# A change to a kernel

A Trainium2 kernel in raw Bass. Each change is traced through the code before it is run; then its result is given, and at the end why.

## The inputs

From the reference program:

~~~python
D_MODEL = 1024
BATCH = 1
SEQ = 128
DEPTH = 1
DEC_BATCH = 1
DEC_SEQ = 1024
PAST_LEN = 128
F32 = jnp.float32
GRID_W = 64
EPS = 1e-6
NEG = -1e30
M_HEADS = 4
M_WIDTH = D_MODEL // 2
M_DH = M_WIDTH // M_HEADS
M_CHUNK = 64
A_HEADS = 8
A_KV = 2
A_REP = A_HEADS // A_KV
A_DH = (D_MODEL // 2) // A_HEADS
WINDOW = 128
BLOCK = 128
ROPE_BASE = 10000.0
IN_SIZES = (M_WIDTH, M_WIDTH, M_WIDTH, M_WIDTH, 4 * M_HEADS, A_HEADS * A_DH, A_KV * A_DH, A_KV * A_DH)
IN_COLS = 4 * M_WIDTH + 4 * M_HEADS + (A_HEADS + 2 * A_KV) * A_DH
N_KEYS = 128
N_EXPERTS = N_KEYS * N_KEYS
P_HEADS = 8
P_DKEY = 256
P_HALF = P_DKEY // 2
P_TOPK = 16
P_TOKBLK = 128
kernel_name = 'hybrid_mlstm_swa_peer_diffusion_step'
_drawn_inputs = setup_inputs
def setup_inputs(seed: int = 0) -> dict:
    key = jax.random.key(seed)
    ks = jax.random.split(key, 28)
    def nrm(k, shape, s=1.0):
        return (s * jax.random.normal(k, shape)).astype(F32)
    gate_base = jnp.tile(jnp.repeat(jnp.array([0.0, 3.0], F32), M_HEADS), 2)
    return {
        'x_prompt': nrm(ks[0], (BATCH, SEQ, D_MODEL)),
        'x_sample': nrm(ks[1], (DEC_BATCH, DEC_SEQ, D_MODEL)),
        'c': nrm(ks[2], (DEC_BATCH, D_MODEL)),
        'cache_attn_k': nrm(ks[3], (DEC_BATCH, DEPTH, PAST_LEN, A_KV, A_DH)),
        'cache_attn_v': nrm(ks[4], (DEC_BATCH, DEPTH, PAST_LEN, A_KV, A_DH)),
        'state_mlstm_C': nrm(ks[5], (DEC_BATCH, DEPTH, 2, M_HEADS, M_DH, M_DH)),
        'state_mlstm_n': nrm(ks[6], (DEC_BATCH, DEPTH, 2, M_HEADS, M_DH)),
        'state_mlstm_m': nrm(ks[7], (DEC_BATCH, DEPTH, 2, M_HEADS)),
        'c_ctx': nrm(ks[8], (D_MODEL,)),
        'w_ada': nrm(ks[9], (DEPTH, D_MODEL, 6 * D_MODEL), D_MODEL ** -0.5),
        'b_ada': nrm(ks[10], (DEPTH, 6 * D_MODEL), 0.01),
        'norm1_g': 1.0 + nrm(ks[11], (DEPTH, D_MODEL), 0.05),
        'norm2_g': 1.0 + nrm(ks[12], (DEPTH, D_MODEL), 0.05),
        'w_in': nrm(ks[13], (DEPTH, D_MODEL, IN_COLS), D_MODEL ** -0.5),
        'b_gates': gate_base + nrm(ks[14], (DEPTH, 4 * M_HEADS), 0.5),
        'mh_norm_g': 1.0 + nrm(ks[15], (DEPTH, M_WIDTH), 0.05),
        'q_norm_g': 1.0 + nrm(ks[16], (DEPTH, A_DH), 0.05),
        'k_norm_g': 1.0 + nrm(ks[17], (DEPTH, A_DH), 0.05),
        'sink_logits': nrm(ks[18], (DEPTH, A_HEADS)),
        'w_out': nrm(ks[19], (DEPTH, D_MODEL, D_MODEL), D_MODEL ** -0.5),
        'peer_w_q': nrm(ks[20], (DEPTH, D_MODEL, P_HEADS * P_DKEY), D_MODEL ** -0.5),
        'peer_sub_a': nrm(ks[21], (DEPTH, N_KEYS, P_HALF), P_HALF ** -0.5),
        'peer_sub_b': nrm(ks[22], (DEPTH, N_KEYS, P_HALF), P_HALF ** -0.5),
        'peer_u': nrm(ks[23], (DEPTH, N_EXPERTS, D_MODEL), D_MODEL ** -0.5),
        'peer_v': nrm(ks[24], (DEPTH, N_EXPERTS, D_MODEL), P_HEADS ** -0.5),
    }
def setup_inputs(seed=0):
    import zlib
    import numpy as np
    out = dict(_drawn_inputs(seed))
    spreads = {}
    factors = {'state_mlstm_C': 5.638,
     'state_mlstm_n': 8.0,
     'state_mlstm_m': 8.0,
     'mh_norm_g': 3.198,
     'q_norm_g': 7.988,
     'sink_logits': 44.354}
    for name, (base, spread) in spreads.items():
        noise = np.random.default_rng([zlib.crc32(name.encode()), seed]).standard_normal(out[name].shape)
        drawn = base * np.exp(spread * noise) if base else spread * noise
        out[name] = __import__('jax').numpy.asarray(drawn.astype(out[name].dtype))
    for name, factor in factors.items():
        out[name] = (out[name] * factor).astype(out[name].dtype)
    return out
~~~

## The kernel

This version passes the check below. Parts that the changes do not touch are left out, as marked.

~~~python
from contextlib import ExitStack
from itertools import chain
import numpy as np
import concourse.bass as bass
from concourse import mybir
ALU = mybir.AluOpType
ACT = mybir.ActivationFunctionType
AX = mybir.AxisListType
F32 = mybir.dt.float32
U32 = mybir.dt.uint32
P = 128
D = 1024
# ... lines 13 to 28 left out
C1 = P + 1
# ... lines 30 to 46 left out
CELL = MW + MH * C1
# ... lines 48 to 182 left out
def gate_rows(dve, g, t, c, both=None):
# ... lines 184 to 212 left out
def cell_kv(g, x):
    g.kk.append(x[:, 0:MW].rearrange("p (h n) -> p h n", h=MH))
    g.v1.append(x[:, MW:CELL].rearrange("p (h n) -> p h n", h=MH))
def cell_buffers(g, ssb):
# ... lines 217 to 221 left out
    g.num2 = ssb("ml_num", [P, 2, MH, C1])
    g.den = [ssb(f"ml_den{d}", [P, MH]) for d in range(2)]
    g.cs2 = ssb("ml_c", [P, 2, MH, C1])
# ... lines 225 to 228 left out
    g.kk, g.v1 = [], []
# ... lines 230 to 254 left out
def weighted_keys(pool, g, i, d):
    return pool.tensor_tensor(g.kk[i], g.kk[i], g.cols[d][:, 3, :].unsqueeze(2).to_broadcast([P, MH, P]), ALU.mult)
# ... lines 257 to 281 left out
def project_in(nc, g, io):
# ... lines 283 to 286 left out
    with ExitStack() as ctx:
# ... lines 288 to 356 left out
        with nc.Block() as block:
# ... lines 358 to 433 left out
            def _(pool):
                pool.memset(gates[:], 0.0).then_inc(s_gz, 1)
                pool.memset(g.ends[:], 0.0).then_inc(s_gz, 1)
                pool.memset(kv_v[:, :, P:C1], 1.0).then_inc(s_gz, 1)
# ... lines 438 to 737 left out
def mix_and_experts(nc, g, io):
# ... lines 739 to 742 left out
    UNITS = 2 * TILES
    ML = 3 * UNITS
# ... lines 745 to 771 left out
        after = picks(t, i - 1) + pieces(parts(t)[i - 1][1])
# ... lines 773 to 804 left out
    def kv_next(u):
        for v in range(u + 1, UNITS):
# ... lines 807 to 841 left out
    with ExitStack() as ctx:
# ... lines 843 to 848 left out
        qkT, kk, v1, cols, ew, num, den = g.qkT, g.kk, g.v1, g.cols, g.ew, g.num, g.den
# ... lines 850 to 875 left out
        c0 = [x[:, 0:MH * C1].rearrange("p (h n) -> p h n", h=MH) for x in early]
# ... lines 877 to 924 left out
        R = [x[:].rearrange("p (h n) -> p h n", n=256) for x in (acc[1], qP[0], qP[1])]
# ... lines 926 to 931 left out
        s_gk = sem("ml_gk_ready")
# ... lines 933 to 938 left out
        s_t = sem("ml_inter_scaled")
        s_o = sem("ml_intra_done")
        s_n = sem("ml_num_ready")
        s_cd = sem("ml_c_done")
        s_cn = sem("ml_c_updated")
# ... lines 944 to 1015 left out
        with nc.Block() as block:
            @block.sync
            def _(sp):
# ... lines 1019 to 1111 left out
                def load_values(u, after):
                    t, d = divmod(u, 2)
                    sp.wait_ge(s_o, after * 2 + 2)
                    sp.wait_ge(s_cd, after * 2 + 2)
# ... lines 1116 to 1118 left out
                def mlstm():
                    for u in range(UNITS + 1):
# ... lines 1121 to 1124 left out
                        if 0 < u < UNITS - 1:
# ... lines 1126 to 1133 left out
                        if u in (1, 2):
# ... lines 1135 to 1137 left out
                            sp.wait_ge(s_cn, 4 * u)
                            sp.dma_start(io.new_c[d], cs[d]).then_inc(s_so[d], 16)
                            sp.dma_start(io.new_m[d], g.mx[32 * d:32 * d + MH, end:end + 1]).then_inc(s_so[d], 16)
                        if 2 <= u < UNITS - 2:
# ... lines 1142 to 1150 left out
                        sp.dma_start(gate2[:], g.gate_dram[COND + 1:COND + 1 + 1, :].to_broadcast([P, D])).then_inc(s_g2, 16)
                    if t and r == 12:
                        store_y(t - 1)
                    if t == STREAMED - 1 and r == WQ_AT:
                        sp.wait_ge(s_qd, NSIDE * STREAMED)
                        sp.wait_ge(s_x1o, TILES * 16)
                        for half in range(2):
                            part = slice(half * HALF, (half + 1) * HALF)
                            for k in range(KD):
                                sp.dma_start(w_q[:, k, part], io.w_q[k * P:(k + 1) * P, part]).then_inc(s_wqr[half], 16)
                sp.wait_ge(g.s_kv_out, 16 * TILES)
                sp.wait_ge(g.s_qkT_out, 16 * TILES)
                sp.wait_ge(g.s_aqT_out, 16 * TILES)
                load_head(0)
                for d in range(2):
                    sp.dma_start(c0[d], io.c0[d]).then_inc(s_so[d], 16)
                sp.dma_start(sink[:], io.sink).then_inc(s_small, 16)
                sp.dma_start(mhg[:], io.mh_g[0:1, :].rearrange("o (k p) -> p (o k)", p=P),
                             allow_slow_non_contiguous=True).then_inc(s_small, 16)
                load_h(0)
                sp.dma_start(x1[:], io.x[0]).then_inc(s_x, 16)
                drive(begin, pair, mixer, route, mlstm)
                load_x1(TILES - 1)
                for b in range(2):
                    hc = slice(b * 512, (b + 1) * 512)
                    sp.wait_ge(s_out, TILES + b)
                    sp.dma_start(io.y[TILES - 1][:, hc], h2r[(TILES - 1) % 2][0][:, hc]).then_inc(s_st, 16)
                for d in range(2):
                    sp.wait_ge(s_so[d], 48)
                sp.wait_ge(s_st, TILES * 16 + 16)
            @block.gpsimd
            def _(pool):
                c = Count(pool, s_pool)
                def mixer(t):
                    for k in range(SUBS):
                        if k == 4:
                            if t:
                                pool.wait_ge(s_hl, t * 32)
                                c.link(pool.tensor_tensor(hs, hs, hq[:], ALU.add))
                            else:
                                pool.wait_ge(s_hd, 2)
                                c.link(pool.tensor_tensor(hs, hd[0], hd[1], ALU.add))
                            pool.tensor_tensor(hq[:], hs, hs, ALU.mult).then_inc(s_hs, 1)
                        if k == 8:
                            pool.wait_ge(s_hr, t + 1)
                            pool.wait_ge(s_mo, t * 16 + 16)
                            hv = hs.rearrange("p (h n) -> p h n", h=MH)
                            c.link(pool.tensor_tensor(hv, hv, hr[:].unsqueeze(2).to_broadcast([P, MH, P]), ALU.mult))
                            pool.tensor_tensor(hs, hs, sg[:], ALU.mult).then_inc(s_mixm, 1)
                        yield
                def route(t):
                    for _ in range(steps_of(t)):
                        yield
                def fetch(n):
                    t, r = divmod(n, PAIRS)
                    for i, (first, heads) in enumerate(parts(t)):
                        if r == first * TOPK // NC:
                            pool.wait_ge(s_route, routed(t, i))
                    for cg in range(NC):
                        i = r * NC + cg
                        j = i % GROUP
                        pool.indirect_dma_start(out=ring[j][:], out_offset=None, in_=io.uv,
                                                in_offset=bass.IndirectOffsetOnAxis(ap=eidx[t % 2][:, i:i + 1], axis=0),
                                                ).then_inc(s_g[j], 16)
                def turn_rows(u):
                    t, d = divmod(u, 2)
                    ti = tiles(t)[d]
                    if u >= 4:
                        pool.wait_ge(s_col, u - 3)
                    pool.tensor_copy(g.rfix[d][:], g.rows[d][:, ti * P:ti * P + P]).then_inc(s_r, 1)
                def divided(u):
                    d = u % 2
                    if u >= 4:
                        pool.wait_ge(s_hst[d], 16 * (u // 2 - 1))
                    pool.wait_ge(s_den, u + 1)
                    pool.tensor_tensor(hd[d].rearrange("p (h n) -> p h n", h=MH), num[d][:, :, 0:P],
                                       den[d][:].unsqueeze(2).to_broadcast([P, MH, P]), ALU.mult).then_inc(s_hd, 1)
                def mlstm():
                    turn_rows(2)
                    for u in range(UNITS + 1):
# ... lines 1231 to 1237 stand in the diff
                            weighted_keys(pool, g, i, d).then_inc(s_gk, 1)
                        yield
                        if 2 <= u < UNITS:
                            pool.wait_ge(s_e, u - 1)
                            causal(pool, g, d).then_inc(s_em, 1)
                        if u:
                            divided(u - 1)
                        yield
                        yield
                def begin():
                    pool.wait_ge(s_hd, UNITS)
                    for d in range(2):
                        pool.wait_ge(s_hst[d], 16 * (TILES - 1))
                    for n in range(DEPTH):
                        fetch(n)
                def pair(t, r):
                    n = t * PAIRS + r
                    if n + DEPTH < TILES * PAIRS:
                        pool.wait_ge(s_acc, n + 1)
                        fetch(n + DEPTH)
                pool.iota(iota[:], pattern=[[1, TOPK]], base=0, channel_multiplier=0,
                          allow_small_or_imprecise_dtypes=True).then_inc(s_const, 1)
                drive(begin, pair, mixer, route, mlstm)
            @block.tensor
            def _(pe):
                def mixer(t):
                    def score(h):
                        if h < 2:
                            pe.wait_ge(s_x1, t * 2 - 1 + h)
                        if h >= 2:
                            pe.wait_ge(s_pT, heads_before(t, 2) + (h - 1))
                        grp = h // (AH // AKV)
                        half = slice(grp * ADH, (grp + 1) * ADH)
                        lhs = aq[half, h % (AH // AKV), :]
                        pe.matmul(ST[h % 2][:, 0:P], lhs, ckT[half, :], start=True, stop=True)
                        pe.matmul(ST[h % 2][:, P:4 * P], lhs, g.akT[half, t * P:t * P + 3 * P],
                                  start=True, stop=True).then_inc(s_sc, 1)
                    def turn(h):
                        pe.wait_ge(s_p, heads_before(t, 8) + (h + 1))
                        for j in range(4):
                            mm = pe.transpose(ST[h % 2][:, j * P:(j + 1) * P], s[h % 2][:, j * P:(j + 1) * P], g.ident[:])
                        mm.then_inc(s_pTp, 1)
                    def values(h):
                        pe.wait_ge(s_pT, heads_before(t, 2) + (h + 1))
                        if h == 0:
                            pe.wait_ge(s_mixa, t)
                        c0 = (h // (AH // AKV)) * ADH
                        for j in range(4):
                            rhs = cv[:, c0:c0 + ADH] if j == 0 else g.av[:, t + (j - 1), c0:c0 + ADH]
                            mm = pe.matmul(aP[:, h * ADH:(h + 1) * ADH], pT[h % 2][:, j * P:(j + 1) * P], rhs,
                                           start=(j == 0), stop=(j == 3))
                        mm.then_inc(s_pv, 1)
                    def context(k):
                        for b in range(2):
                            for j in range(AH // 2):
                                h = b * (AH // 2) + j
                                half = slice(b * ADH, (b + 1) * ADH)
                                cols_j = slice(j * P, (j + 1) * P)
                                if k == 0:
                                    mm = pe.matmul(ST[b][:, cols_j], aq[half, j, :], g.akT[half, P:2 * P],
                                                   start=True, stop=True)
                                    if j == AH // 2 - 1:
                                        mm.then_inc(s_sc, 1)
                                if k == 2:
                                    if j == 0:
                                        pe.wait_ge(s_p, (b + 1) * (AH // 2))
                                    mm = pe.transpose(ST[b][:, cols_j], s[b][:, cols_j], g.ident[:])
                                    if j == AH // 2 - 1:
                                        mm.then_inc(s_pTp, 1)
                                if k == 4:
                                    if h == 0:
                                        pe.wait_ge(s_pT, 2)
                                    mm = pe.matmul(aP[:, h * ADH:(h + 1) * ADH], pT[b][:, cols_j],
                                                   g.av[:, 1, b * ADH:(b + 1) * ADH], start=True, stop=True)
                                    if h == AH - 1:
                                        mm.then_inc(s_pv, 1)
                    def turn_all(src, done):
                        for k in range(KD):
                            mm = pe.transpose(ST[k // 4][:, (k % 4) * P:(k % 4 + 1) * P], src(k), g.ident[:])
                        mm.then_inc(done, 1)
# ... lines 1318 to 1359 left out
                            pe.wait_ge(s_wq[i], wq_base[i] + 16 * loads(m))
                            w = wq[i]
                        else:
                            pe.wait_ge(s_wqr[half], 16 * KD)
                            w = w_q[:, k, half * HALF:(half + 1) * HALF]
                        if k == 0 and half == 0:
                            pe.wait_ge(s_hTe, t * 2 + 2)
                        if k == 0 and half:
                            pe.wait_ge(s_h2a, (t + 1) * NC)
                            pe.wait_ge(s_h2d, (t + 1) * NC)
                        for b in range(2):
                            mm = pe.matmul(banks[half][b][:], hq2T[:, k, :], w[:, b * 512:(b + 1) * 512],
                                           start=(k == 0), stop=(k == KD - 1))
                        mm.then_inc(s_qd, 1)
                    def turn(half):
                        pe.wait_ge(s_qs, t * 2 + half + 1)
                        for j in range(8):
                            mm = pe.transpose(banks[half][j // 4][:, (j % 4) * P:(j % 4 + 1) * P], qs[:, j * P:(j + 1) * P], g.ident[:])
                        mm.then_inc(s_qt, 1)
                    def score(b):
                        if t == 0 and b == 0:
                            pe.wait_ge(s_keys, 64)
                        pe.wait_ge(s_qT, t * NG + b + 1)
                        if t * NG + b:
                            pe.wait_ge(s_cs, t * NG + b)
                        cc = cP if t else cP0
                        for j in range(4):
                            mm = pe.matmul(cc[:, j, :], qT[b % 2][:, j, :], subT[:, j % 2, :], start=True, stop=True)
                        mm.then_inc(s_c, 1)
                    def turn_x1():
                        pe.wait_ge(s_xn, t + 1)
                        if t:
                            pe.wait_ge(s_qT, t * NG)
                        for j in range(KD):
                            mm = pe.transpose(qq[j // 4][:, (j % 4) * P:(j % 4 + 1) * P], qs[:, j * P:(j + 1) * P], g.ident[:])
                        mm.then_inc(s_xT, 1)
                    def rows(cg):
                        pe.wait_ge(s_qT, t * NG + NG // 2)
                        if cg:
                            pe.wait_ge(s_h2a, t * NC + cg)
                            pe.wait_ge(s_h2d, t * NC + cg)
                        for j in range(KD):
                            for half in range(NC):
                                mm = pe.matmul(qq[j // 4][half * TOKS:(half + 1) * TOKS, (j % 4) * P:(j % 4 + 1) * P],
                                               hq2T[:, j, cg * TOKS:(cg + 1) * TOKS], g.ident[:], start=True, stop=True)
                        mm.then_inc(s_h2p, 1)
                    for k in range(steps_of(t)):
                        if k == TURN - 1:
                            turn_x1()
                        half, j = query_at(t, k)
                        if half is not None:
                            if j < KD:
                                query(half, j)
                            if j == 8:
                                turn(half)
                            if j == 9:
                                score(2 * half)
                            if j == 10:
                                score(2 * half + 1)
                        if ROWS <= k < ROWS + NC:
                            rows(k - ROWS)
                        yield
                def columns(u):
                    t, d = divmod(u, 2)
                    pe.wait_ge(s_r, u - 1)
                    if u >= 3:
                        pe.wait_ge(s_cols, u - 2)
                    if u == FIRST:
                        pe.matmul(misc[:, 2 * P:2 * P + 2 * MH * TILES], g.ones[:],
                                  ends[:].rearrange("p r h t -> p (r h t)"), start=True, stop=True)
                    gate_columns(pe, g, misc, d, tiles(t)[d], u < FIRST).then_inc(s_col, 1)
                def mlstm():
                    for u in range(UNITS + 1):
                        if u == UNITS:
                            yield
                            yield
                            yield
                            break
                        t, d = divmod(u, 2)
                        yield
# ... lines 1440 to 1446 stand in the diff
                            for j in range(2):
                                h = 2 * p + j
                                if t:
                                    mm = pe.matmul(R[p][:, j, 0:C1], qkT[d][:, h, :], (c0[d] if t == 1 else cs[d])[:, h, :],
                                                   start=True, stop=True)
                            if t:
                                mm.then_inc(s_i, 1)
                        if u:
                            pe.wait_ge(s_n, u * 2)
                        for h in range(MH):
                            mm = pe.matmul(sT[:, h, :], qkT[d][:, MH + h, :], qkT[d][:, h, :], start=True, stop=True)
                        mm.then_inc(s_qk, 1)
                        if 1 <= u < UNITS - 1:
# ... lines 1460 to 1475 stand in the diff
                                    pe.wait_ge(s_t, u * 2 - 3)
                            for j in range(2):
                                h = 2 * p + j
                                mm = pe.matmul((R[0], oE)[p][:, j, 0:C1], ew[d][:, h, :], v1[i][:, h, :], start=True, stop=True)
                            mm.then_inc(s_o, 1)
                        yield
                def begin():
                    pe.wait_ge(s_hd, UNITS)
                def pair(t, r):
                    if t and r == 0:
                        pe.wait_ge(s_gated, t * 2)
                    pe.wait_ge(s_diag, t * PAIRS + r + 1)
                    for b in range(2):
                        for cg in range(NC):
                            i = r * NC + cg
                            mm = pe.matmul(acc[b][cg * TOKS:(cg + 1) * TOKS, :], wsel[:, i % (2 * FILL), :],
                                           ring[i % GROUP][:, D + b * 512:D + (b + 1) * 512],
                                           start=(r == 0), stop=(r == PAIRS - 1))
                        if t == TILES - 1 and r == PAIRS - 1 and b == 0:
                            mm.then_inc(s_acc, 1)
                    mm.then_inc(s_acc, 1)
                drive(begin, pair, mixer, route, mlstm)
            @block.scalar
            def _(act):
                def mixer(t):
                    cnd = min(t, 1)
                    for k in range(SUBS):
                        if k == 6:
                            act.wait_ge(s_hm, t + 1)
                            act.activation(hr[:], hr[:], ACT.Sqrt).then_inc(s_hrt, 1)
                        if t == 0 and k == 1:
                            for h in range(AH):
                                cols_h = slice(h % 4 * P, (h % 4 + 1) * P)
                                if h == 0:
                                    act.wait_ge(s_nm, 1)
                                act.activation(s[h // 4][:, cols_h], ST[h // 4][:, cols_h], ACT.Exp, bias=nmx[:, h:h + 1],
                                               scale=float(ADH) ** -0.5, accum_out=rs[:, h:h + 1]).then_inc(s_p, 1)
                            act.wait_ge(s_dif, 1)
                            act.activation(es[:], es[:], ACT.Exp).then_inc(s_es, 1)
                        if t == 0 and k == 2:
                            act.wait_ge(s_pTp, 2)
                            act.activation(pT[1][:], ST[1][:], ACT.Copy).then_inc(s_pT, 1)
                        if t and k in (1, 3, 5, 7):
                            for h in (k - 1, k):
                                act.wait_ge(s_nm, heads_before(t, 1) + (h + 1))
                                act.activation(s[h % 2][:], s[h % 2][:], ACT.Exp, bias=nmx[:, h:h + 1], scale=-1.0,
                                               accum_out=rs[:, h:h + 1]).then_inc(s_p, 1)
                        if t and k == 7:
                            act.wait_ge(s_dif, t + 1)
                            act.activation(es[:], es[:], ACT.Exp).then_inc(s_es, 1)
                        if t and k in (2, 4, 6, 8):
                            for h in (k - 2, k - 1):
                                act.wait_ge(s_pTp, heads_before(t, 2) + (h + 1))
                                if (t - 1) * AH + h >= 2:
                                    act.wait_ge(s_pv, heads_before(t, 1) + (h - 1))
                                act.activation(pT[h % 2][:], ST[h % 2][:], ACT.Copy).then_inc(s_pT, 1)
                        if k == 10:
                            act.wait_ge(s_mT, t + 1)
                            act.activation(mixT[:, 4:8, :].rearrange("p k n -> p (k n)"), ST[1][:], ACT.Copy).then_inc(s_mTe, 1)
                        yield
                def route(t):
                    banks = (qP if t else qP0,) * 2
                    qq = banks[0]
                    for k in range(steps_of(t)):
                        x1t = x1r if t else x1[:]
                        if k == TURN - 3:
                            if t:
                                act.wait_ge(s_xr, t * 16)
                            else:
                                act.wait_ge(s_x1, 2)
                            act.activation(qs, x1t, ACT.Square, accum_out=ss[:]).then_inc(s_sq, 1)
                        if k == TURN - 2:
                            act.wait_ge(s_ms, t + 1)
                            act.activation(ss[:], ss[:], ACT.Sqrt).then_inc(s_rt, 1)
                        if k == TURN - 1:
                            act.wait_ge(s_rr, t + 1)
                            act.activation(qs, x1t, ACT.Copy, scale=ss[:]).then_inc(s_xn, 1)
                        if k == TURN:
                            act.wait_ge(s_xT, t + 1)
                            cnd = min(t, 1)
# ... lines 1556 to 1593 left out
                def exponentials(u):
# ... lines 1595 to 1597 left out
                    if u >= 4:
                        act.wait_ge(s_gk, u - 3)
# ... lines 1600 to 1608 left out
                def mlstm():
                    for u in range(UNITS + 1):
                        if u == UNITS:
# ... lines 1612 to 1620 left out
                        for p in range(2 if u >= 2 else 0):
                            act.wait_ge(s_i, u * 2 - 3 + p)
                            for j in range(2):
                                h = 2 * p + j
                                last = act.activation(num[d][:, h, :], R[p][:, j, 0:C1], ACT.Copy,
                                                      scale=cols[d][:, 1, h:h + 1])
                            last.then_inc(s_t, 1)
                        if 1 <= u < UNITS - 1:
# ... lines 1629 to 1647 left out
            def _(dve):
# ... lines 1649 to 1781 left out
                def chosen(c, t, i, first, heads):
                    hs4 = slice(first, first + heads)
                    lists = slice(2 * first, 2 * (first + heads))
                    part = slice(first * TOPK, (first + heads) * TOPK)
                    for b in range(first // 2, (first + heads) // 2):
                        dve.wait_ge(s_cs, t * NG + (b + 1))
                        yield from top16(c, range(4 * b, 4 * b + 4), sc, srest, val, idx)
                    v4 = val[:, lists, :].rearrange("p (h s) k -> p h s k", s=2)
                    c4 = cand[:, hs4, :].rearrange("p h (a b) -> p h a b", a=TOPK)
                    c.link(dve.tensor_tensor(c4, v4[:, :, 0, :].unsqueeze(3).to_broadcast([P, heads, TOPK, TOPK]),
                                             v4[:, :, 1, :].unsqueeze(2).to_broadcast([P, heads, TOPK, TOPK]), ALU.add))
                    yield
                    yield from top16(c, range(first, first + heads), cand, rest, top, pos)
                    dve.tensor_tensor(gex[:, hs4], top[:, hs4], top[:, hs4, 0:1].to_broadcast([P, heads, TOPK]),
                                      ALU.subtract).then_inc(s_gd, 1)
                    posf = pos[:, hs4, :].rearrange("p h k -> p (h k)")
                    c.link(dve.tensor_scalar(psel[:, 0, part], posf, 4, None, ALU.logical_shift_right))
                    c.link(dve.tensor_scalar(psel[:, 1, part], posf, TOPK - 1, None, ALU.bitwise_and))
                    c.link(dve.tensor_copy(pself[:, :, part], psel[:, :, part]))
                    c.link(dve.tensor_copy(idf[:, lists, :], idx[:, lists, :]))
                    yield
                    i4 = idf[:, lists, :].rearrange("p (h s) k -> p h s k", s=2)
                    used = flat[:, 0:heads * TOPK * TOPK]
                    h3 = used.rearrange("p (q b) -> p q b", b=TOPK)
                    h4 = used.rearrange("p (h a b) -> p h a b", h=heads, b=TOPK)
                    for side in range(2):
                        c.link(dve.tensor_tensor(h3, pself[:, side, part].unsqueeze(2).to_broadcast([P, heads * TOPK, TOPK]),
                                                 iota[:].unsqueeze(1).to_broadcast([P, heads * TOPK, TOPK]), ALU.is_equal))
                        c.link(dve.tensor_tensor(h4, h4, i4[:, :, side, :].unsqueeze(2).to_broadcast([P, heads, TOPK, TOPK]),
                                                 ALU.mult))
                        c.link(dve.tensor_reduce(ab[:, side, part], h3, AX.X, ALU.add))
                        yield
                    pairs = slice(first * TOPK // NC, (first + heads) * TOPK // NC)
                    for cg in range(NC):
                        tok = slice(cg * TOKS, (cg + 1) * TOKS)
                        of = ab[tok, :, part].rearrange("p s (k n) -> p s k n", n=NC)
                        for half in range(NC):
                            to = eidx[t % 2][half * TOKS:(half + 1) * TOKS, :].rearrange("p (k c) -> p k c", c=NC)
                            ins = dve.scalar_tensor_tensor(to[:, pairs, cg], of[:, 0, :, half], float(P),
                                                           of[:, 1, :, half], ALU.mult, ALU.add)
                    c.link(ins)
                    dve.wait_ge(s_ge, routed(t, i))
                    c.link(dve.tensor_reduce(gsum[:, hs4], gex[:, hs4], AX.X, ALU.add))
                    c.link(dve.reciprocal(gsum[:, hs4], gsum[:, hs4]))
                    for cg in range(NC):
                        tok = slice(cg * TOKS, (cg + 1) * TOKS)
                        of = gex[tok, hs4, :].rearrange("p h (k n) -> p h k n", n=NC)
                        for half in range(NC):
                            to = gates[t % 2][half * TOKS:(half + 1) * TOKS, :].rearrange("p (h k c) -> p h k c", h=PH, c=NC)
                            ins = dve.tensor_tensor(to[:, hs4, :, cg], of[:, :, :, half],
                                                    gsum[tok, hs4].unsqueeze(2).to_broadcast([TOKS, heads, TOPK // NC]), ALU.mult)
                    ins.then_inc(s_route, 1)
                    dve.wait_ge(s_route, routed(t, i))
                    yield
                def mlstm():
                    cm = Count(dve, s_mlc)
                    for u in range(UNITS + 1):
                        if u:
                            finish(u - 1, cm)
                        if u == UNITS:
                            yield
                            yield
                            yield
                            break
                        yield
                        yield
                        d = u % 2
                        dve.wait_ge(s_qk, u + 1)
                        if u >= 2:
                            dve.wait_ge(s_em, u - 1)
                        dve.tensor_tensor(ew[d], sT, ew[d], ALU.mult).then_inc(s_sT, 1)
                        yield
                def kept(u, h):
                    t, d = divmod(u, 2)
                    return cols[d][:, 4, h:h + 1] if u < FIRST else decay[:, d, h, tiles(t)[d]:tiles(t)[d] + 1]
                def finish(u, cm):
                    d = u % 2
                    if u >= 2:
                        dve.wait_ge(s_cols, u - 1)
                    if u in (2, 3):
# ... lines 1862 to 1869 stand in the diff
                            else:
                                dve.scalar_tensor_tensor(cs[d][:, h, :], held_c[:, h, :], kept(u, h),
                                                         R[2 - p][:, j, 0:C1], ALU.mult, ALU.add).then_inc(s_cn, 1)
                        dve.wait_ge(s_o, u * 2 + (p + 1))
                        nv = num[d][:, 2 * p:2 * p + 2, :]
                        if u < 2:
                            dve.tensor_copy(nv, (R[0], oE)[p][:, :, 0:C1]).then_inc(s_n, 1)
                        else:
                            dve.wait_ge(s_t, u * 2 - 3 + p)
                            dve.tensor_tensor(nv, nv, (R[0], oE)[p][:, :, 0:C1], ALU.add).then_inc(s_n, 1)
                    dve.wait_ge(s_n, u * 2 + 2)
                    if u >= 2:
                        dve.wait_ge(s_hd, u - 1)
                    cm.link(dve.scalar_tensor_tensor(den[d][:], num[d][:, :, P], -1.0, num[d][:, :, P], ALU.mult, ALU.max))
                    cm.link(dve.tensor_tensor(den[d][:], den[d][:], cols[d][:, 2, :], ALU.max))
                    dve.reciprocal(den[d][:], den[d][:]).then_inc(s_den, 1)
                def begin():
                    for d in range(2):
                        dve.wait_ge(s_hst[d], 16 * (TILES - 1))
                    dve.tensor_reduce(pick[:], g.ident[:].rearrange("p (s t) -> p t s", s=NC), AX.X, ALU.add).then_inc(s_const, 1)
                    dve.wait_ge(s_const, 2)
                def close(t):
                    dve.wait_ge(s_acc, (t + 1) * PAIRS)
                    dve.wait_ge(s_g2, 16 + 16 * min(t, 1))
                    for b in range(2):
                        hc = slice(b * 512, (b + 1) * 512)
                        dve.tensor_tensor(h2r[t % 2][1][:, hc], acc[b][:], gate2[:, hc], ALU.mult).then_inc(s_gated, 1)
                def add_x1(t):
                    dve.wait_ge(s_gated, t * 2 + 2)
                    dve.wait_ge(s_xi, t * 16 + 16)
                    xo = h2r[t % 2][0]
                    dve.tensor_tensor(xo[:], xo[:], h2r[t % 2][1][:], ALU.add).then_inc(s_out, 1)
                    dve.wait_ge(s_out, t + 1)
                def finish_tile(t):
                    xo, part = h2r[t % 2]
                    for b in range(2):
                        hc = slice(b * 512, (b + 1) * 512)
                        dve.wait_ge(s_acc, (t + 1) * PAIRS + b)
                        dve.tensor_tensor(part[:, hc], acc[b][:], gate2[:, hc], ALU.mult).then_inc(s_gated, 1)
                        dve.wait_ge(s_gated, t * 2 + 1 + b)
                        dve.wait_ge(s_xi, t * 16 + 16)
                        dve.tensor_tensor(xo[:, hc], xo[:, hc], part[:, hc], ALU.add).then_inc(s_out, 1)
                def pair(t, r):
                    n = t * PAIRS + r
                    if r == 0:
                        dve.wait_ge(s_h2a, (t + 1) * NC)
                        dve.wait_ge(s_h2d, (t + 1) * NC)
                    if (r * NC) % FILL == 0:
                        lo = (r * NC) % (2 * FILL)
                        if n > DEPTH:
                            dve.wait_ge(s_acc, n - DEPTH)
                        dve.tensor_tensor(wsel[:, lo:lo + FILL, :], pick[:].unsqueeze(1).to_broadcast([P, FILL, TOKS]),
                                          gates[t % 2][:, r * NC:r * NC + FILL].unsqueeze(2).to_broadcast([P, FILL, TOKS]),
                                          ALU.mult).then_inc(s_fill, 1)
                    for cg in range(NC):
                        i = r * NC + cg
                        j = i % GROUP
                        col = i % (2 * FILL)
                        dve.wait_ge(s_g[j], 16 * ((t * SLOTS + i) // GROUP + 1))
                        dve.tensor_tensor_reduce(out=ring[j][:, 0:D], in0=ring[j][:, 0:D], in1=h2r[t % 2][cg][:],
                                                 scale=1.0, scalar=0.0, op0=ALU.mult, op1=ALU.add,
                                                 accum_out=dot[:, col:col + 1]).then_inc(s_dot, 1)
                    if t and r == 0:
                        close(t - 1)
                    if t and r == 8:
                        add_x1(t - 1)
                dve.wait_ge(s_const, 1)
                drive(begin, pair, mixer, route, mlstm)
                finish_tile(TILES - 1)
def program(nc, tensors):
    ctx = ExitStack()
    io = Names()
    io.x = tensors["x"]
    io.cond_cols = tensors["cond_cols"]
    io.w_ada = tensors["w_ada"]
    io.b_ada = tensors["b_ada"]
    io.norm_cols = tensors["norm_cols"]
    io.w_in = tensors["w_in"]
    io.b_gates = tensors["b_gates"]
    io.head_norm = tensors["head_norm"]
# ... lines 1950 to 2084 left out
OUTS = {
    "y": (TILES, P, D),
    "new_kv": (P, 2 * AKV * ADH),
    "new_c": (2, P, MH, C1),
# ... lines 2089 to 2109 left out
~~~

## The check

Each version is built for the chip and then run in the instruction-level simulator with its race detector on. The run must end, and the outputs must be finite and agree with the reference within bounds. A version can fail by a data race, a semaphore race, a deadlock, NaN or inf, wrong values, a read of memory that it has not written, or a refusal by the build. The simulator fills memory that was never written with NaN and refuses most reads of bytes that still belong to an earlier tile.

## Change 1, to the kernel above

~~~diff
--- before.py
+++ after.py
@@ -1231,7 +1231,7 @@
                         t, d = divmod(u, 2)
                         if 2 <= u < UNITS - 1:
                             turn_rows(u + 1)
-                        if 2 <= u < UNITS:
+                        if 2 <= u < UNITS - 2:
                             pool.wait_ge(s_cols, u - 1)
                             i = kv_of(u)
                             pool.wait_ge(s_ldk[i], W_IN_DONE + 16 * kv_loads(u))
@@ -1440,7 +1440,9 @@
                         if t:
                             pe.wait_ge(s_ldq[d], t * 16 + 16)
                         if u:
-                            pe.wait_ge(s_cn, u * 4)
+                            pe.wait_ge(s_cn, min(u, UNITS - 2) * 4)
+                        if u == UNITS - 1:
+                            pe.wait_ge(s_n, u * 2 - 1)
                         if t == 1:
                             pe.wait_ge(s_so[d], 16)
                         for p in range(2):
@@ -1460,16 +1462,18 @@
                             columns(u + 1)
                         yield
                         if t:
-                            pe.wait_ge(s_gk, u - 1)
+                            if u < UNITS - 2:
+                                pe.wait_ge(s_gk, u - 1)
                             pe.wait_ge(s_ldk[kv_of(u)], W_IN_DONE + 16 * kv_loads(u))
                         i = kv_of(u)
                         for p in range(2):
                             if p and t:
                                 pe.wait_ge(s_t, u * 2 - 2)
-                            for j in range(2):
-                                h = 2 * p + j
-                                mm = pe.matmul(R[2 - p][:, j, 0:C1], kk[i][:, h, :], v1[i][:, h, :], start=True, stop=True)
-                            mm.then_inc(s_cd, 1)
+                            if u < UNITS - 2:
+                                for j in range(2):
+                                    h = 2 * p + j
+                                    mm = pe.matmul(R[2 - p][:, j, 0:C1], kk[i][:, h, :], v1[i][:, h, :], start=True, stop=True)
+                                mm.then_inc(s_cd, 1)
                             if p == 0:
                                 pe.wait_ge(s_sT, u + 1)
                                 if t:
@@ -1862,8 +1866,9 @@
                         dve.wait_ge(s_so[d], 48)
                     held_c = c0[d] if u in (2, 3) else cs[d]
                     for p in range(2):
-                        dve.wait_ge(s_cd, u * 2 + (p + 1))
-                        for j in range(2):
+                        if u < UNITS - 2:
+                            dve.wait_ge(s_cd, u * 2 + (p + 1))
+                        for j in range(2 if u < UNITS - 2 else 0):
                             h = 2 * p + j
                             if u < 2:
                                 dve.tensor_copy(cs[d][:, h, :], R[2 - p][:, j, 0:C1]).then_inc(s_cn, 1)
~~~

### Trace

1. The hunks in order.
- Pool `mlstm`: `weighted_keys` and its waits on `s_cols` and `s_ldk[i]` now run for `2 <= u < UNITS - 2`. It touches `kk[i]`, `cols[d][:, 3]` and `s_gk`.
- PE, inter part: the `s_cn` wait becomes `min(u, UNITS - 2) * 4`, and the last unit adds a wait of `u * 2 - 1` on `s_n`. This guards `R[0]`, `R[1]` and `cs[d]`.
- PE, state part: the `s_gk` wait and the matmuls into `R[2 - p]` with `s_cd` are dropped for the last two units.
- DVE `finish`: the `s_cd` wait and the writes of `cs[d]` with `s_cn` are dropped for the last two units.

2. Sizes. `UNITS = 2 * TILES`. SEQ 128 and DEC_SEQ 1024 give one prompt tile and eight sample tiles, so TILES is taken as 9, UNITS 18, and the skipped units are 16 and 17 (t = 8, d = 0 and 1). The constants in the diff are relative to UNITS, so the checks below hold for any such count.

3. Is the dropped state read later? Unit 16 reads `cs[0]`, written by finish(14). Unit 17 reads `cs[1]`, written by finish(15). What finish(16) and finish(17) used to write would be read by units 18 and 19, which do not exist. The stores `sp.dma_start(io.new_c[d], cs[d])` stand under `if u in (1, 2)` and wait for 4 or 8. They take the prompt state only. No printed output uses the last update.

4. `s_cn` count. Each finish(u) for u = 0 to 15 adds 2 x 2 = 4, for a total of 64. PE waits are u = 1: 4; u = 8: 32; u = 15: 60; u = 16: 64; u = 17: min(17, 16) * 4 = 64. All are reachable. At u = 17 the value 64 covers finish(15), the last writer of `cs[1]`.

5. `s_gk` count. Pool increments for u = 2 to 15: after unit v the value is v - 1, and the total is 14. PE at unit 2 waits for 1, and at unit 15 for 14. For 16 and 17 the wait is gone. The other waiter is ACT: `if u >= 4: act.wait_ge(s_gk, u - 3)`. For u = 17 that is 14, exactly the total; for u = 16 it is 13. Its purpose also holds: exponentials(17) overwrites `cols[1]`, whose last Pool reader in `weighted_keys` is unit 15, the fourteenth increment. No hang here.

6. `s_cd` count. PE adds 2 per unit for u = 0 to 15, total 32. DVE waits at most 15 * 2 + 2 = 32. SP's `load_values(u, after)` waits `s_cd >= after * 2 + 2`, so `after` must not exceed 15. Could a load follow unit 16? The call and its arguments are left out (1126 to 1133). Loading behind the just-finished unit u - 1, for u up to 16, gives at most 15 and 32, which fits. A load behind 16 could only serve 17, through the same buffer. The deciding argument is unseen, so this remains a residual risk rather than a finding.

7. `R[0]` at unit 17. `R[0]` receives inter p = 0, then intra p = 0, which DVE reads in finish through `(R[0], oE)[p]`. Formerly `s_cn >= 68` stood after finish(16)'s p = 0 numerator on the same DVE queue. Now 64 says nothing about finish(16). Does the new wait replace it? `s_n` gains 2 per unit: finish(16), p = 0 brings it to 33, and `u * 2 - 1` for u = 17 is 33. The increment hangs on the very instruction that reads `R[0]`, so the write of inter p = 0 is ordered behind that read. At unit 16 the old wait of 64 still applies unchanged, because finish(15) still updates its state.

8. `R[1]` at unit 17. Writers are inter p = 1 and the state matmul of p = 1 (`R[2 - 1]`). Unit 16 now writes only inter p = 1, read by ACT, with `s_t` at 2 * 16 - 2 = 30 when done. PE keeps `pe.wait_ge(s_t, u * 2 - 2)` under `if p and t`, outside the new condition, so unit 16 passes 30 before its second intra pair. Unit 17's write to `R[1]` is later on the same queue. The last DVE state read of `R[1]` is finish(15), behind 64. `R[2]` is not touched by PE after unit 15 in this part.

9. `oE` and `sT` at unit 17. Before `sT`, PE waits `s_n >= 34`, so finish(16), p = 1 has read `oE` before intra p = 1 of unit 17 rewrites it. During inter matmuls DVE may be reading `oE` while PE writes `R[0]` and `R[1]`. The Trainium skill's PSUM page makes a collision out of two engines in the same bank and quadrant. Each R view is 2 x 256 fp32, or 2048 bytes, one full bank, and `oE` cannot share it. That overlap closes.

10. Does the new PE wait form a cycle? finish(16), p = 0 needs `s_o >= 33`, from PE unit 16, and `s_t >= 29`, from ACT on inter p = 0 of unit 16. Both precede unit 17 on PE. PE's unit 16 intra needs `s_sT >= 17`, from the DVE trip for u = 16, before finish(16). DVE's wait there on `s_em >= 15` is fed by Pool u = 16, whose `causal` waits `s_e` and remains. No cycle appears.

11. DVE without the `s_cd` wait. finish(16) goes straight to `s_o >= 33 + p` and `s_t >= 29 + p` before reading and writing `num[0]`. The `s_o` increment is issued after the old `s_cd` one, so it covers at least as much. For u = 17 the values are 35, 36, 31 and 32. `den` still follows `s_n >= u * 2 + 2`, `s_hd` and, at the top, `s_cols >= u - 1`.

12. Pool without its removed waits. At u = 16 and 17 Pool no longer waits for `s_cols` or `s_ldk`. `turn_rows(17)` has its own `s_col >= 14`, `causal` has `s_e`, and `divided` has `s_den`. None reads `kk` or `cols`. Skipping the in-place weighting leaves `kk[i]` raw, but its only printed reader, the state matmul, is skipped too; `v1[i]` is read by PE after the retained `s_ldk` wait.

13. Later reuse. Both `begin` functions wait `s_hd >= UNITS`; that chain passes through `s_den`, `s_n`, `s_o` and PE's `s_ldk` wait. Any gather over an old kv buffer, or a matmul into `acc[1]`, is therefore behind every remaining access.

14. Weighing. The printed counts meet exactly (64, 14, 32), and no output loses its source. The riskiest new access is unit 17's inter matmul into `R[0]`, closed by `s_n >= 33`. What stays open is an `s_cd` or `s_cn` wait in SP lines not printed. The forecast is that the version runs to the end and agrees with the reference.

Verdict before the run: it passes the check (chance of passing: 88 in 100).

### Result

The version passed the check. It also gave the right result on a Trainium2 chip.

## Why change 1 passed

A near version failed with a data race:

~~~text
PsumBankConflict: PSUM bank conflict (core 0): PE WRITE(fx_acc1) and the earlier DVE READ(fx_acc1) both use PSUM bank 1, partitions 0-31, and nothing orders them: the earlier instruction is DVE instruction #631 and engine PE is only synchronized with DVE instructions through #628.
Prior Instruction I-17839 : DVE TensorTensor wait:S[ml_inter_scaled]>=29 out=[dt.float32@ml_num_set:[[1032, 128], [1, 258]]] in=[dt.float32@ml_num_set:[[1032, 128], [1, 258]], dt.float32@fx_acc1_set:[[512, 128], [256, 2], [1, 129]]] op=AluOpType.add  update:S[ml_num_ready]++1
[cut]
~~~

From that version to this one:

~~~diff
--- before.py
+++ after.py
@@ -1442,4 +1442,6 @@
                         if u:
                             pe.wait_ge(s_cn, min(u, UNITS - 2) * 4)
+                        if u == UNITS - 1:
+                            pe.wait_ge(s_n, u * 2 - 1)
                         if t == 1:
                             pe.wait_ge(s_so[d], 16)
~~~

The weak place is `R[0]` at the last unit. The dropped state update also carried an ordering: with four `s_cn` increments per unit, the former wait of 68 stood behind the state updates in the second half of `finish(16)`, so behind its first numerator add. The cap `min(u, UNITS - 2) * 4` leaves 64, which is met inside `finish(15)`.

Without another wait, unit 17's inter matmul into `R[p]` with p = 0 may start while DVE still adds `(R[0], oE)[p]` for unit 16. The near version reports that pair: a PE write against a DVE add that waits for `ml_inter_scaled` >= 29. That is `u * 2 - 3 + p` with u = 16 and p = 0, on `fx_acc1`, the buffer behind `R[0]`.

`pe.wait_ge(s_n, u * 2 - 1)` is 33, the increment carried by that add (32 from units 0 to 15, then one). The deciding rule comes from the message and the Trainium skill's PSUM page: two engines must not touch one bank and quadrant unordered. `R[1]` needs nothing new: its last DVE reader is `finish(15)`, behind 64, and ACT's read in unit 16 is behind `s_t` >= 30.

The trace in hindsight. The forecast was right, and step 7 decided it: 64 against the former 68, and `s_n` at 33 on the instruction that reads `R[0]`. The near version's message names the same pair and confirms UNITS 18 from step 2. Step 13 is false in "Both `begin` functions wait `s_hd >= UNITS`": three are printed. Pool and PE wait so, while DVE waits `s_hst[d]` >= 16 * 8 = 128. Its conclusion concerns Pool gathers and PE matmuls and stands. Step 6 left the `after` argument open, and step 14 left unseen SP waits on `s_cd` and `s_cn` open; the passing run settles that none exceeds 32 or 64. Step 5 on what `exponentials` overwrites, and step 12 on what `causal` reads, rested on left-out lines.

To carry over. When a skipped update takes its semaphore increments with it and a wait is capped to match, list every read the old count also ordered, such as another engine's read of the same PSUM bank, and find the wait that now covers each.
